# A change to a kernel

A Trainium2 kernel in Tile. Each change is traced through the code before it is run; then its result is given, and at the end why.

## The inputs

From the reference program:

~~~python
D_MODEL = 1024
BATCH = 1
SEQ = 512
DEPTH = 2
N_A_LAYERS = DEPTH // 2
N_B_LAYERS = DEPTH - N_A_LAYERS
D_SSM = D_MODEL
SSM_GROUP = 16
N_GROUPS = D_SSM // SSM_GROUP
STATE = 64
N_HEADS = 16
HEAD_DIM = 64
D_ATT = N_HEADS * HEAD_DIM
D_FF = 2816
CONV_W = 3
Q_BLOCK = 128
EPS = 1e-6
DT_MIN = 1e-3
DT_MAX = 1e-1
kernel_name = "yoco_s5_stickbreaking_convffn"
_drawn_inputs = setup_inputs
def setup_inputs(seed: int = 0) -> dict:
    key = jax.random.key(seed)
    ks = jax.random.split(key, 24)
    f32 = jnp.float32
    nrm = lambda k, shape, s: jax.random.normal(k, shape, f32) * s
    n_idx = jnp.arange(STATE, dtype=f32)
    return {
        "x": jax.random.normal(ks[0], (BATCH, SEQ, D_MODEL), f32),
        "norm_mix": 1.0 + nrm(ks[1], (DEPTH, D_MODEL), 0.02),
        "norm_ffn": 1.0 + nrm(ks[2], (DEPTH, D_MODEL), 0.02),
        "norm_kv": 1.0 + nrm(ks[3], (D_MODEL,), 0.02),
        "norm_final": 1.0 + nrm(ks[4], (D_MODEL,), 0.02),
        "ssm_w_in": nrm(ks[5], (N_A_LAYERS, D_MODEL, D_SSM), D_MODEL ** -0.5),
        "ssm_a_re": -0.5 * jnp.exp(nrm(ks[6], (N_A_LAYERS, N_GROUPS, STATE), 0.05)),
        "ssm_a_im": math.pi * n_idx + nrm(ks[7], (N_A_LAYERS, N_GROUPS, STATE), 0.01),
        "ssm_log_dt": jax.random.uniform(ks[8], (N_A_LAYERS, N_GROUPS), f32,
                                         minval=math.log(DT_MIN), maxval=math.log(DT_MAX)),
        "ssm_b_re": nrm(ks[9], (N_A_LAYERS, N_GROUPS, STATE, SSM_GROUP), (2 * SSM_GROUP) ** -0.5),
        "ssm_b_im": nrm(ks[10], (N_A_LAYERS, N_GROUPS, STATE, SSM_GROUP), (2 * SSM_GROUP) ** -0.5),
        "ssm_c_re": nrm(ks[11], (N_A_LAYERS, N_GROUPS, SSM_GROUP, STATE), (2 * STATE) ** -0.5),
        "ssm_c_im": nrm(ks[12], (N_A_LAYERS, N_GROUPS, SSM_GROUP, STATE), (2 * STATE) ** -0.5),
        "ssm_d": nrm(ks[13], (N_A_LAYERS, N_GROUPS, SSM_GROUP), 1.0),
        "ssm_w_glu": nrm(ks[14], (N_A_LAYERS, D_SSM, 2 * D_MODEL), D_SSM ** -0.5),
        "kv_w": nrm(ks[15], (D_MODEL, 2 * D_ATT), D_MODEL ** -0.5),
        "attn_w_q": nrm(ks[16], (N_B_LAYERS, D_MODEL, D_ATT), D_MODEL ** -0.5),
        "attn_w_o": nrm(ks[17], (N_B_LAYERS, D_ATT, D_MODEL), D_ATT ** -0.5),
        "ffn_w_up": nrm(ks[18], (DEPTH, D_MODEL, 2 * D_FF), D_MODEL ** -0.5),
        "ffn_conv_w": nrm(ks[19], (DEPTH, CONV_W, 1, D_FF), CONV_W ** -0.5),
        "ffn_conv_b": nrm(ks[20], (DEPTH, D_FF), 0.01),
        "ffn_w_down": nrm(ks[21], (DEPTH, D_FF, D_MODEL), D_FF ** -0.5),
    }
def setup_inputs(seed=0):
    import zlib
    import numpy as np
    out = dict(_drawn_inputs(seed))
    spreads = {}
    factors = {'norm_mix': 5.397,
     'norm_ffn': 2.792,
     'norm_kv': 5.365,
     'norm_final': 2.871,
     'ssm_a_re': 8.0,
     'ssm_b_re': 3.203,
     'ssm_b_im': 3.168,
     'ssm_c_re': 3.215,
     'ssm_c_im': 3.161,
     'ffn_conv_b': 8.0}
    for name, (base, spread) in spreads.items():
        noise = np.random.default_rng([zlib.crc32(name.encode()), seed]).standard_normal(out[name].shape)
        drawn = base * np.exp(spread * noise) if base else spread * noise
        out[name] = __import__('jax').numpy.asarray(drawn.astype(out[name].dtype))
    for name, factor in factors.items():
        out[name] = (out[name] * factor).astype(out[name].dtype)
    return out
~~~

## The kernel

This version passes the check below. Parts that the changes do not touch are left out, as marked.

~~~python
from contextlib import ExitStack
import concourse.bass as bass
import concourse.tile as tile
from concourse import mybir
from concourse._compat import with_exitstack
F32 = mybir.dt.float32
F32R = mybir.dt.float32r
I32 = mybir.dt.int32
AF = mybir.ActivationFunctionType
ALU = mybir.AluOpType
MUL, ADD, SUB, MAX, MIN = ALU.mult, ALU.add, ALU.subtract, ALU.max, ALU.min
PSUM = bass.MemoryType.PSUM
DRAM = bass.MemoryType.DRAM
P = 128
S = 512
KT = 8
NH = 16
FT = 22
# ... lines 19 to 24 stand in the diff
    return ap.unsqueeze(axis).to_broadcast(shape)
@with_exitstack
def trunk(ctx: ExitStack, tc: tile.TileContext, A, out):
    nc = tc.nc
# ... lines 29 to 42 stand in the diff
        (eng or V).scalar_tensor_tensor(out=o, in0=a, scalar=s, in1=b, op0=op0, op1=op1)
    def tt(o, a, b, op, eng=None):
        (eng or V).tensor_tensor(out=o, in0=a, in1=b, op=op)
    def ts(o, a, s1, s2=None, op0=MUL, op1=None):
        if s2 is None:
# ... lines 48 to 67 stand in the diff
            n = ks.stop - ks.start
            r3 = raw.rearrange("p (k n) -> p k n", k=n)
            tt(r3, r3, bc(g, 2, [P, n, 8 * P // n]), MUL)
        hi = wp.tile([P, 8 * P], F32R, tag="hi", name=name + "h")[:, :cols * P]
        lo = wp.tile([P, 8 * P], F32R, tag="lo", name=name + "l")[:, :cols * P]
        SC.copy(out=hi, in_=raw)
        tt(lo, raw, hi, SUB)
        return hi, lo
    def gemm(bank, w, xs, k0=0, k1=KT):
        hi, lo = w
        for k in range(k0, min(k1, len(xs))):
            xh, xl = xs[k]
            c = slice(k * P, (k + 1) * P)
            mm(bank, hi[:, c], xh, k == 0, False)
            mm(bank, hi[:, c], xl, False, False)
# ... lines 83 to 89 stand in the diff
            ho = h.rearrange("p (j c) -> p j c", j=8)
            lo_ = l.rearrange("p (j c) -> p j c", j=8)
        if gain is None:
            SC.copy(out=ho, in_=xk)
            tt(lo_, xk, ho, SUB)
        else:
# ... lines 96 to 167 stand in the diff
                stt(r, k, -0.693359375, zc, MUL, ADD)
                stt(r, k, 2.12194440054690583e-4, r, MUL, ADD)
                cs = [1.0 / 5040, 1.0 / 720, 1.0 / 120, 1.0 / 24, 1.0 / 6, 0.5, 1.0]
                ts(p, r, cs[0])
                for c in cs[1:]:
                    stt(p, p, c, r, ADD, MUL)
                e = s32(dt=I32)
                ts(e, k, 127.0, 8388608.0, ADD, MUL)
                o = s32()
                stt(o, p, 1.0, e.bitcast(F32), ADD, MUL)
                return o
# ... lines 179 to 185 stand in the diff
            stt(r, k, -4.837512969970703125e-4, r, MUL, ADD)
            stt(r, k, -7.54978995489188e-8, r, MUL, ADD)
            r2 = op2(r, r, MUL)
            sn, cs_ = s32(), s32()
            sc_ = [1.0 / 362880, -1.0 / 5040, 1.0 / 120, -1.0 / 6]
            ts(sn, r2, sc_[0])
# ... lines 192 to 205 left out
            sg = s32()
            V.tensor_copy(out=sg, in_=kb)
            ts(sg, sg, -1.0, 1.0, MUL, ADD)
            sq = op2(b0, sg, MUL)
            cq = op2(sg, sq, SUB)
            cosp = op2(op2(cs_, cq, MUL), op2(sn, sq, MUL), SUB)
            sinp = op2(op2(sn, cq, MUL), op2(cs_, sq, MUL), ADD)
# ... lines 213 to 223 left out
            def cmul(xr, xi, yr, yi, o_r, o_i, tmp):
                ta, tb = tmp
                tt(ta, xr, yr, MUL)
                tt(tb, xi, yi, MUL)
                tt(o_r, ta, tb, SUB)
                tt(ta, xr, yi, MUL)
                tt(tb, xi, yr, MUL)
                tt(o_i, ta, tb, ADD)
            pwr, pwi, pws = L("pwr", [32, 9]), L("pwi", [32, 9]), L("pws", [32, 9])
            V.memset(pwr[:, :, 0], 1.0)
# ... lines 234 to 240 stand in the diff
                cmul(pwr[:, :, 1:1 + n], pwi[:, :, 1:1 + n],
# ... lines 242 to 253 stand in the diff
            tt(bad, tmpb, bar, SUB)
            tt(bas, tmpb, bar, ADD)
            bdr, bdi = L("bdr", [32, 32]), L("bdi", [32, 32])
# ... lines 257 to 428 stand in the diff
            acts = []
            for f in range(f0, f1):
                wg = load_split(A["w_up"][layer, f, 0], 8, name="wg")
                bg = B("fg")
                gemm(bg, wg, xs)
# ... lines 434 to 451 stand in the diff
            for n in range(KT):
                w = load_split(A["w_dn"][layer, n][:, f0 * P:f1 * P], f1 - f0, name="wd")
                bd = B("fd")
                gemm(bd, w, acts)
# ... lines 456 to 485 stand in the diff
                    yield
            def proj_v(quad):
                ws = [load_split(A["w_v"][quad, i], 8, name="w_v",
# ... lines 489 to 495 stand in the diff
                        o = b[:, 256 * a:256 * a + 256]
                        for k, (xh, xl) in enumerate(xs):
                            wh, wl = (t.rearrange("p (k n) -> p k n", n=256)[:, k % 4] for t in ws[k // 4])
                            mm(o, xh[:, c], wh, a == 0 and k == 0, False)
                            mm(o, xh[:, c], wl, False, False)
# ... lines 501 to 507 stand in the diff
                    d5 = vv[:, 2 * half:2 * half + 2].rearrange("p i (q e) n -> p i q e n", e=2)
                    for e in range(2):
                        hp = slice(64 * e, 64 * e + 64)
                        lp = slice(64 - 64 * e, 128 - 64 * e)
                        src = t5[:, :, :, e]
                        SC.copy(out=d5[:, :, :, e, hp], in_=src)
                        tt(d5[:, :, :, e, lp], src, d5[:, :, :, e, hp], SUB)
                    yield
            kq, vvs = {}, {}
# ... lines 517 to 519 left out
            class Head:
                def __init__(self, pair, e, ot):
                    self.pair, self.e, self.ot = pair, e, ot
                    self.rows = slice(64 * e, 64 * e + 64)
                def at(self, kb, skip=0):
                    i, c0 = place[kb]
                    return self.z[i][:, c0 + skip * P:c0 + width[kb]]
# ... lines 527 to 533 stand in the diff
                        q = slice(kb * P, S)
                        mm(o, kh[rows, kc], qh[rows, q], kb != 1, False)
                        mm(o, kh[rows, kc], ql[rows, q], False, False)
                        mm(o, kl[rows, kc], qh[rows, q], False, False)
                        if kb == 1:
                            mm(self.z[0][:, 0:2 * P], idr, mkr, False, False)
# ... lines 540 to 558 left out
                def cumulate(self):
                    for i, (wd, kbs) in enumerate(banks):
                        for l in self.L[i]:
                            mm(self.z[i][:, :wd], tri, l[:, :wd], False, False)
                            for kb in kbs:
                                c0 = place[kb][1]
                                src = l[:, c0:c0 + width[kb]]
                                for k0 in range(kb):
                                    mm(self.at(k0, kb - k0), onr, src, False, False)
                def weights(self):
                    self.w = []
                    for z, (wd, _) in zip(self.z, banks):
                        w, wh, wl = W2("w"), W2("wh", F32R), W2("wl", F32R)
                        with tc.issue_after(lnexp.ins):
                            SC.activation(out=wh[:, :wd], in_=z[:, :wd], func=AF.Exp)
                            SC.activation(out=w[:, :wd], in_=z[:, :wd], func=AF.Exp)
# ... lines 575 to 581 stand in the diff
                            c0 = place[kb][1]
                            for wx in self.w[i]:
                                mm(ob[:, kb * P:S], vvs[self.pair // 2][:, kb, 2 * (self.pair % 2) + self.e], wx[:, c0:c0 + width[kb]],
                                   first, kb == 0)
                                first = False
                    e, rows = self.e, self.rows
                    tl = W2("ol")
                    lrows = slice(64 - 64 * e, 128 - 64 * e)
                    SC.copy(out=tl[rows], in_=ob[lrows])
# ... lines 591 to 597 stand in the diff
                for pair in range(1, 8):
                    yield from proj_kq(pair)
                    if pair % 2 == 0:
# ... lines 601 to 608 left out
                    out_proj(n, 4, 7)
                    yield
# ... lines 611 to 617 stand in the diff
            os_, osp, wos = [], [], {}
            for _ in proj_kq(0):
                pass
            for _ in proj_v(0):
                pass
            at = [0]
            fill = stream()
# ... lines 625 to 631 stand in the diff
            cur.softplus()
            for i in range(16):
                at[0] = i
                nxt = head(i + 1) if i < 15 else None
                cur.cumulate()
                cur.weights()
# ... lines 638 to 644 left out
                cur = nxt
            split_o(7)
            for n in range(KT):
# ... lines 648 to 651 left out
                tt(x[:, n], x[:, n], wos[n][1], ADD)
                st_next(n)
    class Next:
        def __init__(self, gain, split=True):
            self.st, self.gain, self.xs, self.split = Stat(), gain, [], split
        def __call__(self, n):
# ... lines 658 to 690 stand in the diff
    import numpy as np
    def units(w):
        k, n = w.shape
        return w.reshape(k // P, P, n // P, P).transpose(2, 1, 0, 3).reshape(n // P, P, k)
    def perm(n):
        return np.arange(n).reshape(8, 4, 2, 16).transpose(0, 2, 1, 3).reshape(-1)
    def states(a):
        return a.reshape(32, 2, 64, -1).transpose(1, 2, 0, 3).reshape(P, 32, -1)
    g = np.stack([i["norm_mix"][0], i["norm_ffn"][0], i["norm_kv"], i["norm_mix"][1], i["norm_ffn"][1], i["norm_final"]])
    pm = perm(1024)
# ... lines 701 to 707 stand in the diff
    a["a_im"] = states(i["ssm_a_im"][0])[:, :, 0]
    a["ldt"] = states(np.broadcast_to(i["ssm_log_dt"][0][:, None], (64, 64)))[:, :, 0]
    a["b_re"] = states(i["ssm_b_re"][0])
# ... lines 711 to 718 stand in the diff
    a["mask"] = np.tile(np.tril(np.ones((P, P), np.float32)) * np.float32(-1e30), (1, 2))
    a["w_k"] = units(i["kv_w"][:, :1024])
    a["w_v"] = i["kv_w"][:, 1024:].reshape(2, 4, P, 4, 256).transpose(3, 0, 2, 1, 4).reshape(4, 2, P, 1024)
    a["w_q"] = units(i["attn_w_q"][0])
    a["w_o"] = units(i["attn_w_o"][0])
    up = i["ffn_w_up"]
    a["w_up"] = np.stack([np.stack([units(up[l][:, :2816]), units(up[l][:, 2816:])], 1) for l in range(2)])
# ... lines 726 to 744 left out
~~~

## The check

Each version is built for the chip and then run in the instruction-level simulator with its race detector on. The run must end, and the outputs must be finite and agree with the reference within bounds. A version can fail by a data race, a semaphore race, a deadlock, NaN or inf, wrong values, a read of memory that it has not written, or a refusal by the build. The simulator fills memory that was never written with NaN and refuses most reads of bytes that still belong to an earlier tile. Tile gives a tile its slot at its first write; tiles of one tag take their slots in the order in which the code first writes them, while other ready work may be reordered; a deadlock over slots is found when the kernel is built.

## Change 1, to the kernel above

~~~diff
--- before.py
+++ after.py
@@ -19,6 +19,7 @@
 FF_CHUNKS = ((0, 8), (8, 15), (15, 22))
 EPS = 1e-6
 AW = 22
+TP = {"ta": 10, "tb": 7}
 MAGIC = 12582912.0
 NMIX0, NFFN0, NKV, NMIX1, NFFN1, NFIN = range(6)
 def bc(ap, axis, shape):
@@ -29,14 +30,31 @@
     V, SC, PE, GP = nc.vector, nc.scalar, nc.tensor, nc.gpsimd
     const = ctx.enter_context(tc.tile_pool(name="const", bufs=1))
     wp = ctx.enter_context(tc.tile_pool(name="wp", bufs=3))
-    tp = ctx.enter_context(tc.tile_pool(name="tp", bufs=42))
+    tp = ctx.enter_context(tc.tile_pool(name="tp", bufs=1))
     sm = ctx.enter_context(tc.tile_pool(name="sm", bufs=2))
-    ps = ctx.enter_context(tc.tile_pool(name="ps", bufs=8, space=PSUM))
     dr = ctx.enter_context(tc.tile_pool(name="dr", bufs=3, space=DRAM))
-    def T(name, dt=F32):
-        return tp.tile([P, S], dt, tag="t", name=name)
-    def B(name):
-        return ps.tile([P, S], F32, tag="b", name=name)
+    cur = {}
+    class Work:
+        def __init__(self, name, space=None, **bufs):
+            self.name, self.space, self.bufs = name, space, bufs
+        def __enter__(self):
+            kw = {"space": self.space} if self.space else {}
+            self.pool = tc.tile_pool(name=self.name, bufs=1, **kw)
+            cur["p" if self.space else "w"] = (self.pool.__enter__(), self.bufs)
+        def __exit__(self, *a):
+            self.pool.__exit__(*a)
+    def Banks(name, **bufs):
+        return Work(name, PSUM, **bufs)
+    def T(name, dt=F32, tag=None):
+        if tag in TP:
+            return tp.tile([P, S], dt, tag=tag, name=name, bufs=TP[tag])
+        pool, bufs = cur["w"]
+        return pool.tile([P, S], dt, tag=tag, name=name, bufs=bufs[tag])
+    def N(name, tag, bufs):
+        return sm.tile([P, S], F32, tag=tag, name=name, bufs=bufs)
+    def B(name, tag="b"):
+        pool, bufs = cur["p"]
+        return pool.tile([P, S], F32, tag=tag, name=name, bufs=bufs[tag])
     def mm(o, lhsT, rhs, start, stop):
         PE.matmul(o, lhsT=lhsT, rhs=rhs, start=start, stop=stop, skip_group_check=True)
     def stt(o, a, s, b, op0, op1, eng=None):
@@ -48,20 +66,20 @@
             V.tensor_scalar(out=o, in0=a, scalar1=s1, scalar2=None, op0=op0)
         else:
             V.tensor_scalar(out=o, in0=a, scalar1=s1, scalar2=s2, op0=op0, op1=op1)
+    cst = const.tile([P, 6, KT], F32, name="gn")
+    nc.sync.dma_start(out=cst, in_=A["gn"])
     x = const.tile([P, KT, S], F32, name="x")
     for k in range(KT):
         nc.sync.dma_start(out=x[:, k], in_=A["xT"][:, k])
-    cst = const.tile([P, 6, KT], F32, name="gn")
-    nc.scalar.dma_start(out=cst, in_=A["gn"])
     ident = const.tile([P, P], F32, name="ident")
     nc.scalar.dma_start(out=ident, in_=A["ident"])
     ones = const.tile([P, P], F32, name="ones")
     GP.memset(ones, 1.0)
     def gcol(i, k):
         return cst[:, i, k:k + 1]
-    def load_split(src, cols, gain=None, name="w"):
-        raw = wp.tile([P, 8 * P], F32, tag="raw", name=name + "r", bufs=4)[:, :cols * P]
-        nc.sync.dma_start(out=raw, in_=src)
+    def load_split(src, cols, gain=None, name="w", dma=None):
+        raw = wp.tile([P, 8 * P], F32, tag="raw", name=name + "r", bufs=3)[:, :cols * P]
+        (dma or nc.sync).dma_start(out=raw, in_=src)
         if gain is not None:
             i, ks = gain if isinstance(gain, tuple) else (gain, slice(0, KT))
             g = cst[:, i, ks]
@@ -83,7 +101,8 @@
             mm(bank, lo[:, c], xh, False, k == k1 - 1)
     def split_x(k, gain, perm=False):
         xk = x[:, k]
-        h, l = T("xh", F32R), T("xl", F32R)
+        tag = "ta" if k < 5 else "tb"
+        h, l = T("xh", F32R, tag), T("xl", F32R, tag)
         ho, lo_ = h, l
         if perm:
             xk = xk.rearrange("p (c j) -> p j c", j=8)
@@ -96,72 +115,117 @@
             SC.activation(out=ho, in_=xk, func=AF.Copy, scale=gcol(gain, k))
             stt(lo_, xk, gcol(gain, k), ho, MUL, SUB)
         return h, l
+    def rstd(b, stag="st"):
+        v = sm.tile([P, 4], F32, name="sv")
+        ts(v, b[:, 0:4], 1.0 / 1024.0, EPS, MUL, ADD)
+        it = sm.tile([P, 4], I32, name="si")
+        ts(it, v.bitcast(I32), 1, op0=ALU.logical_shift_right)
+        f = sm.tile([P, 4], F32, name="sf")
+        V.tensor_copy(out=f, in_=it)
+        yi = sm.tile([P, 4], I32, name="sy")
+        ts(yi, f, -1.0, 1597463007.0, MUL, ADD)
+        r = sm.tile([P, 4], F32, name="sr0")
+        V.tensor_copy(out=r, in_=yi.bitcast(F32))
+        for n in range(3):
+            q = sm.tile([P, 4], F32, name="sq2")
+            tt(q, r, r, MUL)
+            stt(q, q, -0.5, v, MUL, MUL)
+            r2 = sm.tile([P, 4], F32, name=f"sr{n + 1}")
+            stt(r2, q, 1.5, r, ADD, MUL)
+            r = r2
+        dg = N("dg", "sq", 2)
+        dg3 = dg.rearrange("p (a c) -> p a c", c=P)
+        tt(dg3, bc(ident, 1, [P, 4, P]), bc(r, 2, [P, 4, P]), MUL)
+        b2 = B("rbp", stag)
+        mm(b2, ones, dg, True, True)
+        rb = N("rb", "rb", 1)
+        SC.copy(out=rb, in_=b2)
+        return rb, r
     class Stat:
         def __init__(self):
             self.acc = None
         def add(self, k):
-            sq = T("sq")
+            sq = N("sq", "sq", 2) if self.acc is not None else N("acc", "acc", 1)
             SC.activation(out=sq, in_=x[:, k], func=AF.Square)
             if self.acc is None:
                 self.acc = sq
             else:
                 tt(self.acc, self.acc, sq, ADD)
-        def finish(self):
-            b = B("stat")
+        def finish(self, stag="st"):
+            b = B("stat", stag)
             for i in range(4):
                 mm(b[:, i:i + 1], self.acc[:, i * P:(i + 1) * P], ones[:, 0:1], True, True)
-            v = sm.tile([P, 4], F32, name="sv")
-            ts(v, b[:, 0:4], 1.0 / 1024.0, EPS, MUL, ADD)
-            it = sm.tile([P, 4], I32, name="si")
-            ts(it, v.bitcast(I32), 1, op0=ALU.logical_shift_right)
-            f = sm.tile([P, 4], F32, name="sf")
-            V.tensor_copy(out=f, in_=it)
-            yi = sm.tile([P, 4], I32, name="sy")
-            ts(yi, f, -1.0, 1597463007.0, MUL, ADD)
-            r = sm.tile([P, 4], F32, name="sr0")
-            V.tensor_copy(out=r, in_=yi.bitcast(F32))
-            for n in range(3):
-                q = sm.tile([P, 4], F32, name="sq2")
-                tt(q, r, r, MUL)
-                stt(q, q, -0.5, v, MUL, MUL)
-                r2 = sm.tile([P, 4], F32, name=f"sr{n + 1}")
-                stt(r2, q, 1.5, r, ADD, MUL)
-                r = r2
-            dg = T("dg")
-            dg3 = dg.rearrange("p (a c) -> p a c", c=P)
-            tt(dg3, bc(ident, 1, [P, 4, P]), bc(r, 2, [P, 4, P]), MUL)
-            b2 = B("rbp")
-            mm(b2, ones, dg, True, True)
-            rb = T("rb")
-            SC.copy(out=rb, in_=b2)
-            return rb, r
-    def s5(xs, rb, st_next):
-        with tc.tile_pool(name="s5", bufs=1) as sp, ExitStack() as wctx:
+            return rstd(b, stag)
+    def s5(st_next):
+        with Banks("s5p", st=1, u=2, kk=1, bt=1, v=1, y=1, yt=1), \
+                tc.tile_pool(name="s5", bufs=1) as sp, ExitStack() as wctx:
             def L(name, shape, bufs=None, dt=F32):
                 return sp.tile([P] + shape, dt, name=name, **({"bufs": bufs} if bufs else {}))
             are, aim, ldt = L("are", [32]), L("aim", [32]), L("ldt", [32])
+            for t, n in ((ldt, "ldt"), (are, "a_re"), (aim, "a_im")):
+                nc.scalar.dma_start(out=t, in_=A[n])
             sd = L("sd", [8])
             eye16 = L("eye16", [16])
-            for t, n in ((are, "a_re"), (aim, "a_im"), (ldt, "ldt"), (sd, "sd"), (eye16, "eye16")):
+            def T16(name, tag):
+                return T(name, tag=tag).rearrange("p (a h) -> p a h", h=16)
+            for t, n in ((sd, "sd"), (eye16, "eye16")):
                 nc.scalar.dma_start(out=t, in_=A[n])
-            def T16(name):
-                return T(name).rearrange("p (a h) -> p a h", h=16)
-            br, bi, ci = T16("br"), T16("bi"), T16("ci")
+            br, bi, ci = T16("br", "p"), T16("bi", "p"), T16("ci", "wv")
             cr = L("cr", [32, 16])
             for t, n in ((br, "b_re"), (bi, "b_im"), (cr, "c_re"), (ci, "c_im")):
                 nc.scalar.dma_start(out=t, in_=A[n])
-            cnt = [0]
-            pctx = ExitStack()
-            pp = pctx.enter_context(tc.tile_pool(name="s5p", bufs=1))
+            def v4(t, a=4):
+                return t.rearrange("p (a b) -> p a b", a=a)
+            u8s, ys = [], []
+            xs, sq, bus = [], [], []
+            for k in range(KT):
+                xg = T("xg", tag="ys")
+                SC.activation(out=xg.rearrange("p (j c) -> p j c", j=8),
+                              in_=x[:, k].rearrange("p (c j) -> p j c", j=8)[:, ::-1], func=AF.Copy,
+                              scale=gcol(NMIX0, k))
+                xs.append(xg)
+            for k in range(KT):
+                t = T("sq", tag="ys")
+                SC.activation(out=t, in_=x[:, k], func=AF.Square)
+                sq.append(t)
+            def w_in(n):
+                raw = wp.tile([P, 8 * P], F32, tag="raw", name="wi", bufs=3)
+                GP.dma_start(out=raw, in_=A["w_in"][n])
+                bu = B("u", "u")
+                for k in range(KT):
+                    mm(bu, raw[:, k * P:k * P + P], xs[k], k == 0, k == KT - 1)
+                bus.append(bu)
+            def u_out(n):
+                u = T("u", tag="ta")
+                tt(u.rearrange("p (j c) -> p j c", j=8), bus[n].rearrange("p (j c) -> p j c", j=8),
+                   rb.rearrange("p (c j) -> p j c", j=8)[:, ::-1], MUL)
+                us = dr.tile([8, 16, 8, 64], F32, tag="us", name="us")
+                nc.sync.dma_start(out=us.rearrange("j h g c -> (h g) j c"), in_=u.rearrange("p (j c) -> p j c", j=8))
+                u8 = T("u8", tag="ta")
+                nc.sync.dma_start(out=u8, in_=us.rearrange("j h g c -> (j h) (g c)"))
+                u8s.append(u8)
+            w_in(0)
+            bst = B("stat", "st")
+            for k in range(KT):
+                for i in range(4):
+                    mm(bst[:, i:i + 1], sq[k][:, i * P:(i + 1) * P], ones[:, 0:1], k == 0 and i == 0, k == KT - 1)
+            w_in(1)
+            rb, _ = rstd(bst)
+            u_out(0)
+            u_out(1)
+            small, blocks = [], []
             def s32(dt=F32):
-                cnt[0] += 1
-                return pp.tile([P, 32], dt, name=f"q{cnt[0]}")
+                i = len(small)
+                if i % 16 == 0:
+                    blocks.append(T("small", tag=("rv", "xv", "y8")[i // 16]))
+                small.append(blocks[-1][:, 32 * (i % 16):32 * (i % 16) + 32])
+                return small[i] if dt == F32 else small[i].bitcast(dt)
             def op2(a, b, op):
                 o = s32()
                 tt(o, a, b, op)
                 return o
+            zc, k, r, p = s32(), s32(), s32(), s32()
             def exp_acc(z):
-                zc, k, r, p = s32(), s32(), s32(), s32()
                 ts(zc, z, -87.0, 88.0, MAX, MIN)
                 ts(k, zc, 1.4426950408889634, MAGIC, MUL, ADD)
                 ts(k, k, -MAGIC, op0=ADD)
@@ -179,7 +243,6 @@
             dt = exp_acc(ldt)
             mag = exp_acc(op2(are, dt, MUL))
             ph = op2(aim, dt, MUL)
-            k, r = s32(), s32()
             ts(k, ph, 0.6366197723675814, MAGIC, MUL, ADD)
             ts(k, k, -MAGIC, op0=ADD)
             stt(r, k, -1.5703125, ph, MUL, ADD)
@@ -234,7 +297,7 @@
             V.memset(pwi[:, :, 0], 0.0)
             V.tensor_copy(out=pwr[:, :, 1], in_=abr)
             V.tensor_copy(out=pwi[:, :, 1], in_=abi)
-            pt1, pt2 = L("pt1", [32, 4]), L("pt2", [32, 4])
+            pt1, pt2 = (T("pt", tag="k")[:, 0:128].rearrange("p (a b) -> p a b", b=4) for _ in range(2))
             for lo, n in ((2, 1), (3, 2), (5, 4)):
                 b_ = lo - 1
                 sh = [P, 32, n]
@@ -242,12 +305,8 @@
                      pwr[:, :, b_:b_ + 1].to_broadcast(sh), pwi[:, :, b_:b_ + 1].to_broadcast(sh),
                      pwr[:, :, lo:lo + n], pwi[:, :, lo:lo + n], (pt1[:, :, :n], pt2[:, :, :n]))
             tt(pws, pwr, pwi, ADD)
-            rwr, rwi, rws = L("rwr", [32, 8]), L("rwi", [32, 8]), L("rws", [32, 8])
-            for j in range(8):
-                for o, i in ((rwr, pwr), (rwi, pwi), (rws, pws)):
-                    GP.tensor_copy(out=o[:, :, j], in_=i[:, :, 7 - j])
             sh16 = [P, 32, 16]
-            tmpa, tmpb, bbr, bbi = T16("tmpa"), T16("tmpb"), T16("bbr"), T16("bbi")
+            tmpa, tmpb, bbr, bbi = T16("tmpa", "bn"), T16("tmpb", "bn"), T16("bbr", "bt"), T16("bbi", "bt")
             cmul(br, bi, bc(fr, 2, sh16), bc(fi, 2, sh16), bbr, bbi, (tmpa, tmpb))
             bar, bad, bas = L("bar", [32, 16]), L("bad", [32, 16]), L("bas", [32, 16])
             cmul(bbr, bbi, bc(abr, 2, sh16), bc(abi, 2, sh16), bar, tmpb, (tmpa, bas))
@@ -257,172 +316,191 @@
             GP.memset(bdr, 0.0)
             GP.memset(bdi, 0.0)
             for g2 in range(2):
-                rows, cols = slice(64 * g2, 64 * g2 + 64), slice(16 * g2, 16 * g2 + 16)
+                rows, cols = slice(64 * g2, 64 * g2 + 64), slice(g2, 32, 2)
                 SC.copy(out=bdr[rows, :, cols], in_=bbr[rows])
                 SC.copy(out=bdi[rows, :, cols], in_=bbi[rows])
-            cd, cdn, cs2 = L("cd", [32, 16]), L("cdn", [32, 16]), L("cs2", [32, 16])
-            tt(cd, ci, cr, SUB)
+            cdn, cs2 = L("cdn", [32, 16]), L("cs2", [32, 16])
             tt(cdn, cr, ci, SUB)
             tt(cs2, ci, cr, ADD)
             mg2 = op2(mag, mag, MUL)
             mg4 = op2(mg2, mg2, MUL)
             mg8 = L("mg8", [32])
             tt(mg8, mg4, mg4, MUL)
-            rots = [(cosp, sinp)]
-            for _ in range(8):
-                er, ei = rots[-1]
-                nr, ni = s32(), s32()
-                cmul(er, ei, er, ei, nr, ni, (s32(), s32()))
-                rots.append((nr, ni))
+            rot = L("rot", [9, 2, 32])
+            V.tensor_copy(out=rot[:, 0, 0], in_=cosp)
+            V.tensor_copy(out=rot[:, 0, 1], in_=sinp)
+            ra, rb_ = s32(), s32()
+            for i in range(8):
+                er, ei = rot[:, i, 0], rot[:, i, 1]
+                tt(ra, er, er, MUL)
+                tt(rb_, ei, ei, MUL)
+                tt(rot[:, i + 1, 0], ra, rb_, SUB)
+                stt(rot[:, i + 1, 1], er, 2.0, ei, MUL, MUL)
             tb = L("tb", [2, 32, 64])
             V.memset(tb[:, 0, :, 0:1], 1.0)
             V.memset(tb[:, 1, :, 0:1], 0.0)
-            for half in range(2):
+            sp2 = wctx.enter_context(tc.tile_pool(name="s5w", bufs=2))
+            sh8 = [P, 4, 8, 16]
+            def v5(t):
+                return t.rearrange("p (a e h) -> p a e h", a=4, e=8)
+            def rotations(half):
                 hp = slice(16 * half, 16 * half + 16)
                 tbh = tb[:, :, hp]
                 for lv in range(6):
                     n = 1 << lv
                     sh = [P, 2, 16, n]
-                    q1, q2 = (wp.tile([P, 8 * P], F32, tag="raw", name="tq", bufs=4)
-                              .rearrange("p (r q c) -> p r q c", r=2, q=16)[:, :, :, :n] for _ in range(2))
-                    er, ei = rots[3 + lv]
+                    q1, q2 = (wp.tile([P, 8 * P], F32, tag=t, name="tq")
+                              .rearrange("p (r q c) -> p r q c", r=2, q=16)[:, :, :, :n] for t in ("hi", "lo"))
+                    er, ei = rot[:, 3 + lv, 0], rot[:, 3 + lv, 1]
                     tt(q1, tbh[:, :, :, :n], er[:, hp].unsqueeze(1).unsqueeze(3).to_broadcast(sh), MUL)
                     tt(q2, tbh[:, :, :, :n], ei[:, hp].unsqueeze(1).unsqueeze(3).to_broadcast(sh), MUL)
                     tt(tbh[:, 0, :, n:2 * n], q1[:, 0], q2[:, 1], SUB)
                     tt(tbh[:, 1, :, n:2 * n], q1[:, 1], q2[:, 0], ADD)
-            pctx.close()
-            sp2 = wctx.enter_context(tc.tile_pool(name="s5w", bufs=2))
-            def v4(t, a=4):
-                return t.rearrange("p (a b) -> p a b", a=a)
-            sh8 = [P, 4, 8, 16]
-            def v5(t):
-                return t.rearrange("p (a e h) -> p a e h", a=4, e=8)
-            ys = []
-            for n in range(KT):
+            unit = {}
+            def operators(n):
                 pr = slice(4 * n, 4 * n + 4)
-                w = load_split(A["w_in"][n], 8, name="wi")
-                bu = B("u")
-                gemm(bu, w, xs)
-                u = T("u")
-                tt(u.rearrange("p (j c) -> p j c", j=8), bu.rearrange("p (j c) -> p j c", j=8),
-                   rb.rearrange("p (c j) -> p j c", j=8), MUL)
-                us = dr.tile([8, 16, 8, 64], F32, tag="us", name="us")
-                nc.sync.dma_start(out=us.rearrange("g h j c -> (g h) (j c)"), in_=u)
-                u8 = T("u8")
-                u83 = v4(u8, 8)
-                for j in range(8):
-                    nc.sync.dma_start(out=u83[16 * j:16 * j + 16], in_=us.rearrange("g h j c -> j h g c")[j])
-                cmr, cmn = T("cmr"), T("cmn")
-                k1, k2 = T("k1"), T("k2")
+                cmr, cmn = T("cmr", tag="tb"), T("cmn", tag="tb")
+                k1, k2 = T("k1", tag="k"), T("k2", tag="k")
                 tt(v5(k1), bc(cr[:, pr], 2, sh8), bc(pws[:, pr, 0:8], 3, sh8), MUL)
                 tt(v5(k2), bc(cs2[:, pr], 2, sh8), bc(pwi[:, pr, 0:8], 3, sh8), MUL)
                 tt(cmr, k1, k2, SUB)
-                k3 = T("k3")
+                k3 = T("k3", tag="k")
                 tt(v5(k3), bc(cdn[:, pr], 2, sh8), bc(pwr[:, pr, 0:8], 3, sh8), MUL)
                 tt(cmn, k3, k1, SUB)
-                bk = B("kk")
+                bk = B("kk", "kk")
                 for q in range(4):
                     o = bk[32 * q:32 * q + 32, 0:128]
                     mm(o, bdr[:, 4 * n + q], v4(cmr)[:, q], True, False)
                     mm(o, bdi[:, 4 * n + q], v4(cmn)[:, q], False, True)
-                kx = sp2.tile([P, 240], F32, name="kx")
+                kx = sp2.tile([P, 240], F32, name="kx", bufs=1)
                 GP.memset(kx[:, 0:112], 0.0)
                 SC.copy(out=kx[:, 112:240], in_=bk[:, 0:128])
                 stt(kx[:, 112:128], eye16, sd[:, n:n + 1], kx[:, 112:128], MUL, ADD)
-                ksc = dr.tile([8, 16, 240], F32, tag="ks", name="ks")
-                nc.sync.dma_start(out=ksc.rearrange("g h k -> (g h) k"), in_=kx)
+                ksc = dr.tile([4, 8, 16, 2, 128], F32, tag="ks", name="ks")
+                for q in range(4):
+                    k0 = kx[32 * q:32 * q + 32, 0:128]
+                    win = bass.AP(k0.tensor, k0.offset, [list(k0.ap[0]), [16, 8], [1, 128]])
+                    nc.sync.dma_start(out=ksc[q].rearrange("i h g c -> (h g) i c"), in_=win)
                 mt8 = sp2.tile([P, 8, 128], F32, name="m8")
-                for i in range(8):
-                    o = (7 - i) * 16
-                    nc.sync.dma_start(out=mt8[16 * i:16 * i + 16],
-                                      in_=ksc.rearrange("g h k -> h g k")[:, :, o:o + 128])
-                bnr, bni = T("bnr"), T("bni")
-                k1, k2, k3 = T("k1"), T("k2"), T("k3")
-                tt(v5(k1), bc(bar[:, pr], 2, sh8), bc(rws[:, pr], 3, sh8), MUL)
-                tt(v5(k2), bc(bas[:, pr], 2, sh8), bc(rwi[:, pr], 3, sh8), MUL)
+                nc.sync.dma_start(out=mt8.rearrange("p (q g) c -> p q (g c)", q=4),
+                                  in_=ksc.rearrange("q i h g c -> (i h) q (g c)"))
+                bnr, bni = T("bnr", tag="bn"), T("bni", tag="bn")
+                k1, k2, k3 = (T("k", tag="k") for _ in range(3))
+                tt(v5(k1), bc(bar[:, pr], 2, sh8), bc(pws[:, pr, 0:8], 3, sh8), MUL)
+                tt(v5(k2), bc(bas[:, pr], 2, sh8), bc(pwi[:, pr, 0:8], 3, sh8), MUL)
                 tt(bnr, k1, k2, SUB)
-                tt(v5(k3), bc(bad[:, pr], 2, sh8), bc(rwr[:, pr], 3, sh8), MUL)
+                tt(v5(k3), bc(bad[:, pr], 2, sh8), bc(pwr[:, pr, 0:8], 3, sh8), MUL)
                 tt(bni, k3, k1, ADD)
                 bts = []
                 for b_ in (bnr, bni):
-                    pb = B("bt")
+                    pb = B("bt", "bt")
                     for q in range(4):
                         PE.transpose(v4(pb)[:, q], v4(b_)[:, q], ident)
-                    bt = T("bts")
+                    bt = T("bts", tag="bt")
                     SC.copy(out=bt, in_=pb)
                     bts.append(bt)
-                vb = B("v")
+                unit[n] = cmr, cmn, mt8, bts
+            def states(n):
+                pr = slice(4 * n, 4 * n + 4)
+                u83 = v4(u8s[n], 8)
+                bts = unit[n][3]
+                vb = B("v", "v")
                 vb4 = vb.rearrange("p (r q c) -> p r q c", r=2, q=4)
                 for ri in range(2):
                     for q in range(4):
                         for g2 in range(2):
                             mm(vb4[64 * g2:64 * g2 + 64, ri, q],
-                               v4(bts[ri])[:, q, 64 * g2:64 * g2 + 64], u83[:, g2 * 4 + q], True, True)
+                               v4(bts[ri])[:, q, 64 * g2:64 * g2 + 64], u83[:, 2 * q + g2], True, True)
                 tc_, ts_ = tb[:, 0, pr].rearrange("p q c -> p (q c)"), tb[:, 1, pr].rearrange("p q c -> p (q c)")
                 sh2 = [P, 2, 256]
-                p1, p2 = T("p1"), T("p2")
+                p1, p2 = T("p1", tag="p"), T("p2", tag="p")
                 a1, a2 = v4(p1, 2), v4(p2, 2)
                 tt(a1, v4(vb, 2), bc(tc_, 1, sh2), MUL)
                 tt(a2, v4(vb, 2), bc(ts_, 1, sh2), MUL)
-                wv = T("wv")
+                wv = T("wv", tag="wv")
                 tt(wv[:, 0:256], a1[:, 0], a2[:, 1], ADD)
                 tt(wv[:, 256:512], a1[:, 1], a2[:, 0], SUB)
-                rv = T("rv")
-                m_ = sp2.tile([P, 256], F32, name="mt")
+                rv = T("rv", tag="rv")
+                m_ = sp2.tile([P, 256], F32, name="mt", bufs=1)
                 m4 = v4(m_)
                 GP.tensor_copy(out=m4, in_=bc(mg8[:, pr], 2, [P, 4, 64]))
                 GP.memset(m4[:, :, 0:1].rearrange("p q o -> p (q o)"), 0.0)
                 for ri in range(2):
                     c = slice(256 * ri, 256 * ri + 256)
                     V.tensor_tensor_scan(out=rv[:, c], data0=m_, data1=wv[:, c], initial=0.0, op0=MUL, op1=ADD)
-                p1, p2 = T("p1"), T("p2")
+                p1, p2 = T("p1", tag="p"), T("p2", tag="p")
                 a1, a2 = v4(p1, 2), v4(p2, 2)
                 tt(a1, v4(rv, 2), bc(tc_, 1, sh2), MUL)
                 tt(a2, v4(rv, 2), bc(ts_, 1, sh2), MUL)
-                xv = T("xv")
+                xv = T("xv", tag="xv")
                 xv4 = xv.rearrange("p (r q c) -> p r q c", r=2, q=4)
                 GP.memset(xv4[:, :, :, 0:1].rearrange("p r q o -> p (r q) o"), 0.0)
                 r1 = p1.rearrange("p (r q c) -> p r q c", r=2, q=4)
                 r2_ = p2.rearrange("p (r q c) -> p r q c", r=2, q=4)
                 tt(xv4[:, 0, :, 1:64], r1[:, 0, :, 0:63], r2_[:, 1, :, 0:63], SUB)
                 tt(xv4[:, 1, :, 1:64], r1[:, 1, :, 0:63], r2_[:, 0, :, 0:63], ADD)
-                yb = B("y")
+                unit[n] += (xv4,)
+            def outputs(n):
+                u83 = v4(u8s[n], 8)
+                cmr, cmn, mt8, _, xv4 = unit.pop(n)
+                yb = B("y", "y")
                 yb3 = v4(yb)
                 for q in range(4):
                     for g2 in range(2):
-                        mm(yb3[64 * g2:64 * g2 + 64, q], u83[:, g2 * 4 + q], mt8[:, 2 * q + g2], q == 0, False)
+                        mm(yb3[64 * g2:64 * g2 + 64, q], u83[:, 2 * q + g2], mt8[:, 2 * q + g2], q == 0, False)
                 for q in range(4):
                     for ri, cm in ((0, cmr), (1, cmn)):
                         for g2 in range(2):
                             rows = slice(64 * g2, 64 * g2 + 64)
                             mm(yb3[rows, q], xv4[rows, ri, q], v4(cm)[rows, q], False, ri == 1)
-                y8 = T("y8")
+                y8 = T("y8", tag="y8")
                 SC.activation(out=y8.rearrange("p (j q h) -> p q j h", q=4, j=8),
                               in_=yb.rearrange("p (q j h) -> p q j h", q=4, j=8), func=AF.Gelu_apprx_tanh)
-                yt = B("yt")
+                yt = B("yt", "yt")
                 yt3 = v4(yt, 8)
                 for j in range(8):
                     for g2 in range(2):
                         rows = slice(64 * g2, 64 * g2 + 64)
                         mm(yt3[rows, j], y8[rows, 64 * j:64 * j + 64], ident[rows, rows], True, True)
-                yh, yl = T("yh", F32R), T("yl", F32R)
+                yh, yl = T("yh", F32R, "ys"), T("yl", F32R, "ys")
                 SC.copy(out=yh, in_=yt)
                 tt(yl, yt, yh, SUB)
                 ys.append((yh, yl))
+            operators(0)
+            w_in(2)
+            u_out(2)
+            rotations(0)
+            for n in range(KT):
+                if n == 3:
+                    rotations(1)
+                if n + 1 < KT:
+                    operators(n + 1)
+                if n + 3 < KT:
+                    w_in(n + 3)
+                    u_out(n + 3)
+                states(n)
+                outputs(n)
+        with Banks("glp", gl=7, st=1):
+            glu(ys, st_next)
+    def glu(ys, st_next):
         for n in range(KT):
-            wv_ = load_split(A["w_glu"][n, 0], 8, name="wv")
-            bv = B("glv")
+            wv_ = load_split(A["w_glu"][n, 0], 8, name="wv", dma=GP)
+            bv = B("glv", "gl")
             gemm(bv, wv_, ys)
-            wg_ = load_split(A["w_glu"][n, 1], 8, name="wg")
-            bg = B("glg")
+            wg_ = load_split(A["w_glu"][n, 1], 8, name="wg", dma=GP)
+            bg = B("glg", "gl")
             gemm(bg, wg_, ys)
-            sg = T("sg")
+            sg = T("sg", tag="k")
             SC.activation(out=sg, in_=bg, func=AF.Sigmoid)
             tt(sg, bv, sg, MUL)
             xn = x[:, n].rearrange("p (c j) -> p j c", j=8)
             tt(xn, xn, sg.rearrange("p (j c) -> p j c", j=8), ADD)
             st_next(n)
-    def ffn(layer, xs, rb, st_next):
+    def ffn(layer, prev, st_next):
+        with Work(f"ff{layer}", a=24, g=2, acc=2, s=2, u=3), Banks(f"ffp{layer}", b=7, st=1):
+            rb, _ = prev.st.finish()
+            ffn_body(layer, prev.xs, rb, st_next)
+    def ffn_body(layer, xs, rb, st_next):
         cw = const.tile([P, FT, 4], F32, name=f"cw{layer}")
         nc.scalar.dma_start(out=cw, in_=A["conv"][layer])
         for ci, (f0, f1) in enumerate(FF_CHUNKS):
@@ -434,18 +512,18 @@
                 wu = load_split(A["w_up"][layer, f, 1], 8, name="wu")
                 bu = B("fu")
                 gemm(bu, wu, xs)
-                g = T("g")
+                g = T("g", tag="g")
                 tt(g, bg, rb, MUL)
-                acc = T("acc")
+                acc = T("acc", tag="acc")
                 SC.activation(out=acc, in_=g, func=AF.Identity, scale=cw[:, f, 2:3], bias=cw[:, f, 3:4])
                 stt(acc[:, 1:], g[:, :S - 1], cw[:, f, 1:2], acc[:, 1:], MUL, ADD)
                 stt(acc[:, 2:], g[:, :S - 2], cw[:, f, 0:1], acc[:, 2:], MUL, ADD)
-                s = T("s")
+                s = T("s", tag="s")
                 SC.activation(out=s, in_=acc, func=AF.Silu)
-                u = T("u")
+                u = T("u", tag="u")
                 tt(u, bu, rb, MUL)
                 tt(u, u, s, MUL)
-                ah, al = T("ah", F32R), T("al", F32R)
+                ah, al = T("ah", F32R, "a"), T("al", F32R, "a")
                 SC.copy(out=ah, in_=u)
                 tt(al, u, ah, SUB)
                 acts.append((ah, al))
@@ -456,30 +534,34 @@
                 tt(x[:, n], x[:, n], bd, ADD)
                 if ci == len(FF_CHUNKS) - 1:
                     st_next(n)
-    def attention(xs, rb, rtok, st_next):
+    def attention(prev, st_next):
+        with Work("att", aw=24, o=8, kq=10, kv=2), Banks("atp", z=6, d=2):
+            rb, rtok = prev.st.finish("d")
+            attention_body(prev.xs, rb, rtok, st_next)
+    def attention_body(xs, rb, rtok, st_next):
         with tc.tile_pool(name="at", bufs=1) as ap:
             tri = ap.tile([P, P], F32R, name="tri")
             onr = ap.tile([P, P], F32R, name="onr")
             idr = ap.tile([P, P], F32R, name="idr")
             mkr = ap.tile([P, 2 * P], F32R, name="mkr")
             for t, n, wd in ((tri, "ntri", P), (onr, "nones", P), (idr, "ident", P), (mkr, "mask", 2 * P)):
-                raw = T("cr")
+                raw = T("cr", tag="kv")
                 nc.scalar.dma_start(out=raw[:, 0:wd], in_=A[n])
                 V.tensor_copy(out=t, in_=raw[:, 0:wd])
             lnexp = tc.keep_in_program_order(SC.preload_act_table_set("natural_log_exp_and_others"))
             def W2(name, dt=F32):
-                return ap.tile([P, S], dt, tag="aw", name=name, bufs=AW)
+                return T(name, dt, "aw")
             def proj_kq(pair):
                 kq[pair] = []
                 for nm, gain, sc in (("w_k", NKV, 1.0), ("w_q", NMIX1, 0.125)):
                     w = load_split(A[nm][pair], 8, gain=gain, name=nm)
-                    b = B(nm)
+                    b = B(nm, "d")
                     gemm(b, w, xs, k1=4)
                     yield
                     gemm(b, w, xs, k0=4)
-                    t = T("kq")
+                    t = T("kq", tag="kv")
                     stt(t, b, sc, rb, MUL, MUL)
-                    h, l = T("kqh", F32R), T("kql", F32R)
+                    h, l = T("kqh", F32R, "kq"), T("kql", F32R, "kq")
                     SC.copy(out=h, in_=t)
                     tt(l, t, h, SUB)
                     kq[pair].append((h, l))
@@ -489,7 +571,7 @@
                                  gain=(NKV, slice(4 * i, 4 * i + 4))) for i in range(2)]
                 vv = vvs[quad] = ap.tile([P, 4, 4, P], F32R, tag="vv", name="vv", bufs=2)
                 for half in range(2):
-                    b = B("v")
+                    b = B("v", "d")
                     for a in range(2):
                         i = 2 * half + a
                         c = slice(i * P, i * P + P)
@@ -501,7 +583,7 @@
                             mm(o, xl[:, c], wh, False, k == KT - 1)
                         if a == 0:
                             yield
-                    t = T("vt")
+                    t = T("vt", tag="kv")
                     tt(t.rearrange("p (i n) -> p i n", n=256), b.rearrange("p (i n) -> p i n", n=256),
                        bc(rtok[:, 2 * half:2 * half + 2], 2, [P, 2, 256]), MUL)
                     t5 = t.rearrange("p (i q e d) -> p i q e d", i=2, q=2, e=2)
@@ -527,7 +609,7 @@
                 def scores(self):
                     (kh, kl), (qh, ql) = kq[self.pair]
                     rows = self.rows
-                    self.z = [B(f"z{i}") for i in range(3)]
+                    self.z = [B(f"z{i}", "z") for i in range(3)]
                     for kb in (3, 1, 2, 0):
                         o = self.at(kb)
                         kc = slice(kb * P, kb * P + P)
@@ -575,7 +657,7 @@
                         tt(wl[:, :wd], w[:, :wd], wh[:, :wd], SUB)
                         self.w.append((wh, wl))
                 def values(self):
-                    ob = B("ob")
+                    ob = B("ob", "d")
                     first = True
                     for i, (wd, kbs) in enumerate(banks):
                         for kb in kbs[::-1]:
@@ -591,7 +673,7 @@
                     tt(self.ot[rows], ob[rows], tl[rows], ADD)
             def out_proj(n, k0, k1):
                 if k0 == 0:
-                    wos[n] = load_split(A["w_o"][n], 8, name="wo"), B("wo")
+                    wos[n] = load_split(A["w_o"][n], 8, name="wo"), B("wo", "d")
                 w, b = wos[n]
                 gemm(b, w, osp, k0=k0, k1=k1)
             def stream():
@@ -611,7 +693,7 @@
                 while True:
                     yield
             def split_o(k):
-                oh, ol = T("oh", F32R), T("ol", F32R)
+                oh, ol = W2("oh", F32R), W2("ol", F32R)
                 SC.copy(out=oh, in_=os_[k])
                 tt(ol, os_[k], oh, SUB)
                 osp.append((oh, ol))
@@ -625,7 +707,7 @@
             next(fill)
             def head(i):
                 if i % 2 == 0:
-                    os_.append(T("o"))
+                    os_.append(T("o", tag="o"))
                 return Head(i // 2, i % 2, os_[-1])
             cur = head(0)
             cur.scores()
@@ -658,33 +740,26 @@
             self.st.add(n)
             if self.split:
                 self.xs.append(split_x(n, self.gain))
-    n0 = Next(NMIX0, split=False)
-    xs = []
-    for k in range(KT):
-        n0(k)
-        xs.append(split_x(k, NMIX0, perm=True))
-    rb, _ = n0.st.finish()
     stages = A.get("stages", 4)
     nx = Next(NFFN0)
-    s5(xs, rb, nx)
+    with Work("s5t", ys=16, k=3, bn=2, bt=2, p=2, wv=1, rv=1, xv=1, y8=1):
+        s5(nx)
     if stages > 1:
-        rb, _ = nx.st.finish()
         n2 = Next(None)
-        ffn(0, nx.xs, rb, n2)
-        if stages > 2:
-            rb, rtok = n2.st.finish()
-            n3 = Next(NFFN1)
-            attention(n2.xs, rb, rtok, n3)
-            if stages > 3:
-                rb, _ = n3.st.finish()
-                n4 = Next(None, split=False)
-                ffn(1, n3.xs, rb, n4)
-                rb, _ = n4.st.finish()
-                for k in range(KT):
-                    y = T("yo")
-                    stt(y, x[:, k], gcol(NFIN, k), rb, MUL, MUL)
-                    nc.sync.dma_start(out=out[:, k], in_=y)
-                return
+        ffn(0, nx, n2)
+    if stages > 2:
+        n3 = Next(NFFN1)
+        attention(n2, n3)
+    if stages > 3:
+        n4 = Next(None, split=False)
+        ffn(1, n3, n4)
+        with Work("fin", y=4), Banks("finp", st=1):
+            rb, _ = n4.st.finish()
+            for k in range(KT):
+                y = T("yo", tag="y")
+                stt(y, x[:, k], gcol(NFIN, k), rb, MUL, MUL)
+                nc.sync.dma_start(out=out[:, k], in_=y)
+        return
     for k in range(KT):
         nc.sync.dma_start(out=out[:, k], in_=x[:, k])
 def _arrays(i):
@@ -701,7 +776,7 @@
     a = {}
     a["xT"] = i["x"][0].T.reshape(KT, P, S).transpose(1, 0, 2)
     a["gn"] = g.reshape(6, KT, P).transpose(2, 0, 1)
-    a["w_in"] = units(i["ssm_w_in"][0][:, pm])
+    a["w_in"] = units(i["ssm_w_in"][0].reshape(1024, 8, 8, 16).transpose(0, 1, 3, 2).reshape(1024, 1024))
     wg = i["ssm_w_glu"][0][pm]
     a["w_glu"] = np.stack([units(wg[:, :1024]), units(wg[:, 1024:])], 1)
     a["a_re"] = states(i["ssm_a_re"][0])[:, :, 0]
@@ -711,8 +786,8 @@
     a["b_im"] = states(i["ssm_b_im"][0])
     a["c_re"] = states(i["ssm_c_re"][0].transpose(0, 2, 1))
     a["c_im"] = states(i["ssm_c_im"][0].transpose(0, 2, 1))
-    a["sd"] = i["ssm_d"][0].reshape(8, P).T
-    a["eye16"] = np.tile(np.eye(16, dtype=np.float32), (8, 1))
+    a["sd"] = i["ssm_d"][0].reshape(8, 4, 2, 16).transpose(1, 3, 2, 0).reshape(P, 8)
+    a["eye16"] = np.tile(np.repeat(np.eye(16, dtype=np.float32), 2, axis=0), (4, 1))
     a["ident"] = np.eye(P, dtype=np.float32)
     a["ntri"] = -np.tril(np.ones((P, P), np.float32))
     a["nones"] = -np.ones((P, P), np.float32)
~~~

### Trace

1. Hunks in order.
- Pools: `tp` shrinks to tags `ta` 10 and `tb` 7; `Work`/`Banks` set `cur["w"]`, `cur["p"]`; PSUM is split by tag.
- `cst` loads first; `raw` goes from 4 to 3 buffers; `split_x` uses `ta`/`tb`; `rstd` is factored out.
- `s5`: input norm inside, time slots reversed, `s32` carved from `small` blocks, `rws` tables dropped, `bdr` columns interleaved, `us`/`ks` relaid, operators/states/outputs pipelined.
- `glu`, `ffn`, attention: explicit tags; `oh`/`ol` move to `aw`.
- `_arrays`: `w_in`, `sd`, `eye16` reordered.

2. PSUM. s5p: 1+2+1+1+1+1+1 = 8 banks. glp 7+1, ffp 7+1, atp 6+2, finp 1. None exceeds 8, and each pool closes before the next opens.

3. SBUF in `s5`, in bytes.
- const: 16384+192+512+512+704 = 18304. wp: 9 x 4096 = 36864. tp: 17 x 2048 = 34816.
- sm: 4 x 2048, plus 9 small names x 2 x 32 = 8768.
- s5t: 16+3+2+2+2+1+1+1+1 = 29 tiles = 59392.
- s5: are/aim/ldt 384, sd/eye16 96, cr 2048, pw* 3456, ba* 6144, bd* 8192, cdn/cs2 4096, mg8 128, rot 2304, tb 16384 = 43232.
- s5w: kx 960, m8 8192, mt 1024 = 10176.
The total is 211552 against about 208 KiB = 212992, as the Trainium skill's SBUF page gives usable space. It fits by about 1,200 bytes; lines 213 to 223 are left out and could add some.

4. SBUF in attention: 18304+36864+34816+8768, plus 44 x 2048 = 90112, plus tri/onr/idr/mkr 2560 and vv 16384. The sum is 207808, which fits. The ffn pool is 33 tiles, smaller.

5. Time reversal. `xg` takes `[:, ::-1]` over j, so slot j' holds time 7-j. `rb` is reversed the same way in `u_out`. The input operator formerly used `rws[j] = pws[7-j]`; it now reads `pws[:, pr, 0:8]` at e=j', which is the same power. The scan runs over chunks c, which are not reversed. Values agree.

6. Channel order. `w_in` columns become (n,h,g), so partition = 8h+g. `us` is viewed as "(h g) j c": strides 512 and 64 merge. The read "(j h) (g c)" gives partition 16j'+h and natural g. `u83[:, 2 * q + g2]` therefore names group 8n+2q+g2, matching pair 4n+q with half g2 in the parameter layout.

7. Toeplitz block. `cols = slice(g2, 32, 2)` puts K rows at 32q+2h+g2. `ksc[q]` viewed as "(h g) i c" has the same order. The window reads kx[16i+c]; formerly o=(7-i)*16, and with i'=7-i this is the same. The largest index is 112+127 = 239, inside the 240-wide row. Dim 0 alone steps partitions, so the hand-built pattern obeys the SBUF page's rule; the later dims overlap only in a source, which the DMA page permits. `mt8` partition 16i'+h matches `u8`. `sd` transposed (q,h,g,n) and `eye16` repeated by 2 also give 32q+2h+g.

8. Output order: `yt` still lands at 64g2+16q+h, and `w_glu` still uses `pm`. Output j was not reversed, since mt8 columns are natural. This agrees with `xn`.

9. Does `bst` lose columns? Only k=0,i=0 has start, clearing the bank's bits; columns 1 to 3 at k=0 overwrite under cleared bits, later k add. No other group starts in that bank until `rbp`, whose first write waits for `ts(v, ...)` to read. Sound.

10. Can `ys` deadlock? Eight `xg` and eight `sq` fill 16 slots. `xg` lives until `w_in(7)`, emitted at trip n=4 (4+3=7). Trips 0 to 3 write 8 `yh`/`yl` tiles, exactly the freed `sq` slots. At trip 4, `w_in(7)` precedes `outputs(4)`, so the `xg` slots free in time. It is exact but closes, given slots drawn from a free pool.

11. Other s5 tags.
- `ta`: u8 live for n..n+3 plus a passing u, at most 5 of 10.
- `tb`: cmr/cmn for two units, 4 of 7.
- `p`: br/bi end at the `bbr` cmul, before p1. `wv`: ci ends at cs2.
- `rv`/`xv`/`y8` hold small blocks, whose last readers (`ra`, `rb_`, rot) are emitted before `states(0)`.
- `small` allows 48 cells. Visible calls take 26; lines 192 to 205 and 213 to 223 are left out.

12. Closures. `exp_acc` now shares zc, k, r, p from the enclosing scope; it never assigns them, and results go to a fresh `o`. `cur = head(0)` is local to `attention_body`, while `T` and `B` read trunk's `cur`. The list `sq` is rebound only after use. `cd` had no visible reader.

13. Rotations. `rot[:, i+1, 1]` = 2·er·ei equals the former sum. Index 3+lv reaches 8 of 9. `rotations(0)` covers pairs 0 to 15, so n=0..3; `rotations(1)` is emitted at n==3, before states(4). q1/q2 use `hi`/`lo`, free in s5.

14. `sm` singles. `acc`: nx's is read in ffn0's finish, before n2's first add in the last chunk; later ones likewise. `rb`: each is last read before the next finish writes it. ta/tb in ffn0: n2's splits come after the last up-gemm read nx.xs, so the 10 and 6 tiles free. Attention's n3 splits come after all the K, Q and V projections.

15. Attention `d`=2. Could `wo` banks plus `ob` exceed it? z takes six for cur and nxt, so with both live only two banks remained before as well. In the last head, however, the former shared pool had more free banks, and two open `wo` banks before `ob(15)` would now deadlock. How many n the stream opens is in lines 601 to 608, left out.

16. Attention `aw`=24. `oh`/`ol` now share it and stay live until the output projection: up to 14 before `split_o(7)`. One head's weights need 9 and `ol` one: 24 exactly. If the next head's L tiles (6) overlap the current `wh`/`wl` (6) with 14 held, it would be 26. The call order and the time of early splits stand in lines 601 to 608 and 638 to 644, left out. `o=8` keeps every output tile available, consistent with late splitting. Not shown as a fault.

17. Weighing. The layout algebra, banks and printed slot orders all close. The riskiest new access is the windowed read of `kx`, closed by `[16, 8], [1, 128]` ending at column 239. What remains is slot deadlock in attention (`aw`, `d`), then space or small-cell count at build; the printed lines show none of these. The forecast is a pass, with deadlock the likeliest alternative.

Verdict before the run: it passes the check (chance of passing: 69 in 100).

### Result

The version deadlocked.

~~~text
DeadlockException: Deadlock detected!
Tile woh_7644 (needed by I-7646, InstTensorCopy from kernel.py::91) is waiting for a slot of tag 'hi' of pool 'wp' (bufs=3); all of that tag's slots are held by woh_7419, woh_7504, woh_7605.
Tile wor_7759 (needed by I-7760, InstDMACopy from kernel.py::82) is waiting for a slot of tag 'raw' of pool 'wp' (bufs=3); all of that tag's slots are held by wor_7642, wor_7681, wor_7720.
Tile ob_7566 (needed by I-7567, InstMatmult from kernel.py::59) is waiting for a slot of tag 'd' of pool 'atp' (bufs=2); all of that tag's slots are held by wo_7423, wo_7508.
If the tiles on a line above must be live at the same time, raise bufs= for their tag or give some of them another tag.
  line 815, in kernel: with tile.TileContext(nc) as tc:
~~~

## Trying a fix

Step 15 found this: `wo_7423` and `wo_7508` are the two open `wo` banks, and `ob_7566` is the last head's `ob`. Both await `k=7`, which comes after `split_o(7)`; the `raw` and `hi` lines follow. Tag `d` needs 3; `z` can yield one.

~~~diff
--- before.py
+++ after.py
@@ -536,5 +536,5 @@
                     st_next(n)
     def attention(prev, st_next):
-        with Work("att", aw=24, o=8, kq=10, kv=2), Banks("atp", z=6, d=2):
+        with Work("att", aw=24, o=8, kq=10, kv=2), Banks("atp", z=5, d=3):
             rb, rtok = prev.st.finish("d")
             attention_body(prev.xs, rb, rtok, st_next)
~~~

Three `d` slots hold two `wo` banks and `ob`, and PSUM stays at 8 banks. With `z=5`, a third `z` tile of the next head waits for the current head's `weights()`, likely emitted earlier since the call of `nxt.scores()` must stand in the left-out lines after it. The remaining risks are a later slot shortage and values, neither of which this run reached. A pass is likelier than not. Chance of passing: 77 in 100.

The patched version passed the check.

The pass confirms that a third `d` slot breaks the cycle, and that `z=5` is enough for the scores; the patched version was not run on a chip. The patch cures the fault for the check and keeps the tag split. It gives up one `z` slot. That `nxt.scores()` stands after `weights()` is inferred: the printed part of the loop, which is whole up to `cur.weights()`, has no such call, and the lines after it are left out. Letting `ob` draw on `z` instead was not tried.

## Why change 1 failed

The deciding rule is in the message: a tile waits until a slot of its own tag is free, and an idle slot of another tag is no help. Before the change, all banks shared 8 slots of tag `b`. Once no next head is created (`i < 15`), three score banks, two `wo` banks and one `ob` make six, so the last head's result always found room.

On a chip. The build stops while the instructions are being ordered, so no program exists and nothing reaches a chip.

The trace in hindsight. Step 15 reached the fault and dropped it: it wrote that two open `wo` banks before `ob(15)` "would now deadlock", then left the matter to omitted lines. The printed code tells more: `if k0 == 0:` opens a bank held across calls, `out_proj(n, 4, 7)` runs inside the stream and stops before K tile 7, and `split_o(7)` comes only after the head loop. So partial `wo` banks stay open across the last head, and `d=2` allows one beside `ob`. The stream lines that fix the number opened are left out, but the message names two, `wo_7423` and `wo_7508`.

Step 17 did put slot deadlock in `aw` and `d` first among what remained. Its weak point is "the printed lines show none of these", from which it forecast a pass. Step 16's suspicion about `aw` was not borne out: the patched version keeps `aw=24` and passes.

To carry over. When one shared tag is split into several, count for each new tag the tiles that stay live between calls, at the last loop trip as well, and check that a slot remains for any tile of that tag that must be written before those tiles can be released.
